# A change to a kernel

A Trainium2 kernel in Tile. Each change is traced through the code before it is run; then its result is given, and at the end why.

## The inputs

From the reference program:

~~~python
D_MODEL = 1024
BATCH = 1
SEQ = 512
DEPTH = 1
DEC_BATCH = 1
DEC_SEQ = 512
PAST_LEN = 128
PLE_DIM = 256
M_HEADS = 4
M_QK = 128
M_V = 256
M_CHUNK = 64
M_CONV = 5
A_HEADS = 8
A_NOPE = 128
A_ROPE = 64
A_V = 128
Q_LORA = 256
KV_LORA = 256
ROPE_THETA = 10000.0
Q_BLOCK = 128
D_FF = -(-(8 * D_MODEL) // (3 * 256)) * 256
EPS = 1e-6
M_QK_W = 2 * M_HEADS * M_QK
M_V_W = M_HEADS * M_V
M_GATE_W = 4 * M_HEADS
MERGE_W = 2 * D_MODEL
IN_SIZES = (M_QK_W, M_V_W, M_V_W, M_GATE_W, Q_LORA, KV_LORA, A_ROPE, MERGE_W)
IN_W = M_QK_W + 2 * M_V_W + M_GATE_W + Q_LORA + KV_LORA + A_ROPE + MERGE_W
kernel_name = "hybrid_mlstm_mla_encoder"
_drawn_inputs = setup_inputs
def setup_inputs(seed: int = 0) -> dict:
    key = jax.random.key(seed)
    ks = jax.random.split(key, 32)
    def nrm(k, shape, scale):
        return jax.random.normal(k, shape, jnp.float32) * scale
    def gain(k, shape):
        return 1.0 + 0.05 * jax.random.normal(k, shape, jnp.float32)
    i_bias = nrm(ks[10], (DEPTH, 2 * M_HEADS), 0.1)
    f_bias = 3.0 + nrm(ks[11], (DEPTH, 2 * M_HEADS), 0.5)
    return {
        "x_prompt": nrm(ks[0], (BATCH, SEQ, D_MODEL), 1.0),
        "x_sample": nrm(ks[1], (DEC_BATCH, DEC_SEQ, D_MODEL), 1.0),
        "p_prompt": nrm(ks[2], (DEPTH, BATCH, SEQ, PLE_DIM), 1.0),
        "p_sample": nrm(ks[3], (DEPTH, DEC_BATCH, DEC_SEQ, PLE_DIM), 1.0),
        "g_mix": gain(ks[4], (DEPTH, D_MODEL)),
        "w_in": nrm(ks[5], (DEPTH, D_MODEL, IN_W), D_MODEL ** -0.5),
        "b_gate": jnp.concatenate([i_bias, f_bias], axis=-1),
        "conv_w": nrm(ks[6], (DEPTH, M_CONV, M_QK_W), M_CONV ** -0.5),
        "g_mhead": gain(ks[7], (DEPTH, M_V_W)),
        "w_mo": nrm(ks[8], (DEPTH, M_V_W, D_MODEL), M_V_W ** -0.5),
        "g_q": gain(ks[9], (DEPTH, Q_LORA)),
        "w_uq": nrm(ks[12], (DEPTH, Q_LORA, A_HEADS * (A_NOPE + A_ROPE)), Q_LORA ** -0.5),
        "g_kv": gain(ks[13], (DEPTH, KV_LORA)),
        "w_ukv": nrm(ks[14], (DEPTH, KV_LORA, A_HEADS * (A_NOPE + A_V)), KV_LORA ** -0.5),
        "w_ao": nrm(ks[15], (DEPTH, A_HEADS * A_V, D_MODEL), (A_HEADS * A_V) ** -0.5),
        "w_out": nrm(ks[16], (DEPTH, D_MODEL, D_MODEL), D_MODEL ** -0.5),
        "g_ffn": gain(ks[17], (DEPTH, D_MODEL)),
        "w_gate": nrm(ks[18], (DEPTH, D_MODEL, D_FF), D_MODEL ** -0.5),
        "w_up": nrm(ks[19], (DEPTH, D_MODEL, D_FF), D_MODEL ** -0.5),
        "w_down": nrm(ks[20], (DEPTH, D_FF, D_MODEL), D_FF ** -0.5),
        "w_ple": nrm(ks[21], (DEPTH, PLE_DIM, D_MODEL), PLE_DIM ** -0.5),
        "w_ple_gate": nrm(ks[22], (DEPTH, D_MODEL, D_MODEL), D_MODEL ** -0.5),
        "g_final": gain(ks[23], (D_MODEL,)),
    }
def setup_inputs(seed=0):
    import zlib
    import numpy as np
    out = dict(_drawn_inputs(seed))
    spreads = {}
    factors = {'g_mhead': 17.293, 'g_q': 8.0, 'g_kv': 8.0, 'g_ffn': 6.006}
    for name, (base, spread) in spreads.items():
        noise = np.random.default_rng([zlib.crc32(name.encode()), seed]).standard_normal(out[name].shape)
        drawn = base * np.exp(spread * noise) if base else spread * noise
        out[name] = __import__('jax').numpy.asarray(drawn.astype(out[name].dtype))
    for name, factor in factors.items():
        out[name] = (out[name] * factor).astype(out[name].dtype)
    return out
~~~

## The kernel

This version passes the check below. Parts that the changes do not touch are left out, as marked.

~~~python
from contextlib import ExitStack
import concourse.bass as bass
import concourse.tile as tile
from concourse import mybir
from concourse._compat import with_exitstack
F32 = mybir.dt.float32
F32R = mybir.dt.float32r
I32 = mybir.dt.int32
AF = mybir.ActivationFunctionType
ALU = mybir.AluOpType
PSUM = bass.MemoryType.PSUM
DRAM = bass.MemoryType.DRAM
P = 128
T = 512
NB = T // P
G = 2
D = 1024
KD = D // P
# ... lines 19 to 26 left out
COLS = dict(
# ... lines 28 to 37 left out
for _i in range(2):
    W8[f"cq{_i}"] = 25 + _i
# ... lines 40 to 54 left out
def encoder_kernel(ctx: ExitStack, tc: tile.TileContext, a):
# ... lines 56 to 69 left out
    V, S, E, GP = (Engine(e) for e in (nc.vector, nc.scalar, nc.tensor, nc.gpsimd))
    cp = ctx.enter_context(tc.tile_pool(name="const", bufs=1))
    sm = ctx.enter_context(tc.tile_pool(name="sm", bufs=1))
    dr = ctx.enter_context(tc.tile_pool(name="dr", bufs=1, space=DRAM))
    ids = [0]
    def nm(s):
        ids[0] += 1
        return f"{s}_{ids[0]}"
    class Slots:
        def __init__(self, name, side=None, **bufs):
            self.ctx = ExitStack()
            self.pool = self.ctx.enter_context(tc.tile_pool(name=name, bufs=1, side=side, reuse_waits="tile"))
            self.bufs = bufs
        def __call__(self, tag, n, dt=F32, shape=(P, T)):
            return self.pool.tile(list(shape), dt, name=nm(n), tag=tag, bufs=self.bufs[tag])
        def close(self):
            self.ctx.close()
    WP = Slots("WP", wst=2, whi=2, wlo=2)
    EV = Slots("EV", ch=2, bk=2)
    class Banks:
        def __init__(self, name, bufs, tags):
            self.ctx = ExitStack()
            self.pool = self.ctx.enter_context(tc.tile_pool(name=name, bufs=1, space=PSUM, reuse_waits="tile"))
            self.bufs = bufs
            self.tags = {n: t for t, ns in tags.items() for n in ns.split()}
        def __call__(self, n):
            t = self.tags[n]
            return self.pool.tile([P, T], F32, name=nm(n), tag=t, bufs=self.bufs[t])
    pb = [None]
    def banks(name, bufs, **tags):
        if pb[0]:
            pb[0].ctx.close()
        pb[0] = Banks(name, bufs, tags) if name else None
    def bank(n="mm"):
        return pb[0](n)
    banks("P1", dict(mm=3, sc=2, tp=2, bc=1), mm="mm", sc="sT nm", tp="ssc tpc vtp ht", bc="rbc")
# ... lines 106 to 117 left out
    S.activation(out=first, in_=one, func=AF.Copy, scale=one)
    rcol = [cp.tile([P, 2 * NB], F32, name=f"rcol{g}") for g in range(G)]
    hg = cp.tile([P, 8], F32, name="hg")
    V.tensor_scalar(out=hg, in0=cols[:, 24:32], scalar1=0.5, scalar2=None, op0=ALU.mult)
# ... lines 122 to 140 left out
        whi, wlo = w
        bk = bank(bn)[:, tok]
# ... lines 143 to 153 left out
    def rsqrt(src, n, scale):
        w = 8 if n <= 8 else 32
        def tl(k, dt=F32, bufs=2):
            return sm.tile([P, w], dt, name=nm(k), tag=f"{k}{w}", bufs=1 if w != 8 or k in ("ri", "ru", "rv") else bufs)[:, :n]
        v = tl("rv") if w == 8 else src
        V.tensor_scalar(out=v, in0=src, scalar1=scale, scalar2=EPS, op0=ALU.mult, op1=ALU.add)
        sh = tl("ri", I32)
        V.tensor_scalar(out=sh, in0=v.bitcast(I32), scalar1=1, scalar2=None, op0=ALU.logical_shift_right)
        y0 = tl("ry", I32) if w == 8 else sh
        V.tensor_scalar(out=y0, in0=sh, scalar1=-1, scalar2=MAGIC, op0=ALU.mult, op1=ALU.add)
        y = y0.bitcast(F32)
        t = tl("rt")
        V.tensor_tensor(out=t, in0=y, in1=y, op=ALU.mult)
        V.tensor_tensor(out=t, in0=t, in1=v, op=ALU.mult)
        t2 = tl("ru")
        V.scalar_tensor_tensor(out=t2, in0=t, scalar=-10.0 / 3, in1=t, op0=ALU.add, op1=ALU.mult)
        y1 = tl("rx") if w == 8 else y
        V.scalar_tensor_tensor(out=y1, in0=t2, scalar=5.0, in1=y, op0=ALU.add, op1=ALU.mult)
        t = tl("rt")
        V.tensor_tensor(out=t, in0=y1, in1=y1, op=ALU.mult)
        V.scalar_tensor_tensor(out=t, in0=t, scalar=-27.0 / 1024, in1=v, op0=ALU.mult, op1=ALU.mult)
        y2 = tl("rw") if w == 8 else t2
        V.scalar_tensor_tensor(out=y2, in0=t, scalar=0.5625, in1=y1, op0=ALU.add, op1=ALU.mult)
        return y2
    def sumsq(pc, sqs, b0=0, nb=NB):
        for i in range(nb):
            for k, q in enumerate(sqs):
                E.matmul(
                    pc[:, 2 * i : 2 * i + 2], q[:, (b0 + i) * P : (b0 + i + 1) * P], ones[:, 0:2],
                    start=k == 0, stop=k == len(sqs) - 1,
                )
    def spread(r, diag, b0=0, nb=NB):
        rh = sm.tile([P, 8], F32R, name=nm("rh"), tag="rh", bufs=2)[:, 0 : 2 * nb]
        V.tensor_copy(out=rh, in_=r)
        rl = sm.tile([P, 8], F32, name=nm("rl"), tag="rl", bufs=2)[:, 0 : 2 * nb]
        V.tensor_tensor(out=rl, in0=r, in1=rh.bitcast(F32), op=ALU.subtract)
        bc = bank("rbc")[:, b0 * P : (b0 + nb) * P]
# ... lines 191 to 200 left out
    def spread_f32(r, b0=0, nb=NB, bn="rbc"):
        bc = bank(bn)
        for i in range(nb):
            E.matmul(
                bc[:, (b0 + i) * P : (b0 + i + 1) * P], r[:, 2 * i : 2 * i + 1].to_broadcast([P, P]), ident,
                start=True, stop=True,
            )
        return bc[:, b0 * P : (b0 + nb) * P]
    def rstd_bank(sqs, n, sl, keep=None, b0=0, nb=NB):
        pc = bank("ssc")
        sumsq(pc, sqs, b0, nb)
# ... lines 212 to 214 left out
        return spread(r, lambda: sl("tr", "diag", F32R), b0, nb)
    class SumSq:
        def __init__(self, sl, tag):
            self.sl, self.tag, self.sq = sl, tag, []
        def add(self, src, keep=False, tok=slice(0, T)):
            q = self.sl(self.tag, "sq")
            S.activation(out=q[:, tok], in_=src[:, tok], func=AF.Square)
            if self.sq and not keep:
                V.tensor_tensor(out=self.sq[0][:, tok], in0=self.sq[0][:, tok], in1=q[:, tok], op=ALU.add)
            else:
                self.sq.append(q)
        def rstd_bank(self, n, b0=0, nb=NB):
            return rstd_bank(self.sq, n, self.sl, None, b0, nb)
    def gsplit(src, gcol, sl, tag, n):
        hi = sl(tag, n + "h", F32R)
        S.activation(out=hi, in_=src, func=AF.Copy, scale=gcol)
        lo = sl(tag, n + "l", F32R)
        V.scalar_tensor_tensor(out=lo, in0=src, scalar=gcol, in1=hi.bitcast(F32), op0=ALU.mult, op1=ALU.subtract)
# ... lines 233 to 235 left out
    MC = Slots("MC", b1=2)
# ... lines 237 to 249 left out
    def raw(bk, sl=LAT):
# ... lines 251 to 256 left out
    wst, wq = (WP("wst", "wst", F32, (P, 1024)) for _ in range(2))
# ... lines 258 to 322 left out
    def hproj(w, g, out, bk=None):
        V.tensor_tensor(out=out, in0=rs1[g], in1=proj1(w, h[g]) if bk is None else bk, op=ALU.mult)
# ... lines 325 to 330 left out
        V.tensor_tensor(out=s, in0=early["gate", g], in1=rs1[g], op=ALU.mult)
        S.activation(out=s, in_=s, func=AF.Identity, bias=col("b_gate"))
# ... lines 333 to 358 left out
    V.scalar_tensor_tensor(out=u, in0=lf, scalar=-1.0, in1=lf, op0=ALU.mult, op1=ALU.min)
    S.activation(out=u, in_=u, func=AF.Exp)
    V.tensor_scalar(out=z, in0=u, scalar1=2.0, scalar2=None, op0=ALU.add)
    V.reciprocal(out=z, in_=z)
    V.tensor_tensor(out=z, in0=u, in1=z, op=ALU.mult)
    V.tensor_tensor(out=u, in0=z, in1=z, op=ALU.mult)
    V.tensor_scalar(out=q, in0=u, scalar1=1.0 / 17, scalar2=None, op0=ALU.mult)
    for n in (15, 13, 11, 9, 7, 5, 3):
        V.scalar_tensor_tensor(out=q, in0=q, scalar=1.0 / n, in1=u, op0=ALU.add, op1=ALU.mult)
    V.scalar_tensor_tensor(out=q, in0=q, scalar=1.0, in1=z, op0=ALU.add, op1=ALU.mult)
    V.tensor_scalar(out=lf, in0=lf, scalar1=0.0, scalar2=None, op0=ALU.min)
    V.scalar_tensor_tensor(out=lf, in0=q, scalar=-2.0, in1=lf, op0=ALU.mult, op1=ALU.add)
# ... lines 371 to 378 left out
        V.tensor_copy(out=dst[0:32], in_=src[0:32])
        V.tensor_copy(out=dst[32:64], in_=src[32:64, ::-1])
# ... lines 381 to 388 left out
    V.tensor_tensor_scan(out=b, data0=rmask, data1=rf, initial=0.0, op0=ALU.mult, op1=ALU.add)
    A = [row(f"A{d}") for d in range(NB)]
    V.tensor_tensor(out=A[0], in0=ri, in1=b, op=ALU.subtract)
    M = row("M")
    mprev = sm.tile([64, 4], F32, name="mprev")
# ... lines 394 to 414 left out
    V.tensor_tensor(out=em, in0=b, in1=M, op=ALU.add)
    S.activation(out=em, in_=em, func=AF.Exp, scale=-1.0)
    V.tensor_scalar(out=M, in0=M, scalar1=-1.0, scalar2=None, op0=ALU.mult)
# ... lines 418 to 435 left out
    def mlstm_proj(hd):
        qk = [[None, None] for _ in range(G)]
        for qi, nme in enumerate(["q", "k"]):
            w = w8(f"{nme}{hd}")
            ch = 4 * qi + hd
            for g in range(G):
# ... lines 442 to 444 left out
                S.activation(out=acc, in_=bk, func=AF.Copy, scale=cw[2])
# ... lines 446 to 451 left out
                S.activation(out=bk, in_=acc, func=AF.Tanh, scale=0.5)
# ... lines 453 to 456 left out
        for g in range(G):
# ... lines 458 to 471 left out
            for i in range(NB):
# ... lines 473 to 475 left out
                S.activation(out=hi_, in_=src, func=AF.Copy, scale=sc)
# ... lines 477 to 481 left out
        for g in range(G):
            (qh, ql), (kh, kl) = qk[g]
            st = []
            for j in range(NB):
# ... lines 486 to 491 left out
                S.activation(out=s, in_=bk, func=AF.Copy, scale=0.25 * P**-0.5)
# ... lines 493 to 495 left out
        for c in range(2):
            w = w8(f"o{2 * hd + c}")
            for g in range(G):
                to[g][c] = hproj(w, g, M1("to", "to"))
                S.activation(out=to[g][c], in_=to[g][c], func=AF.Tanh, scale=0.5)
                hc = hg[:, 2 * hd + c : 2 * hd + c + 1]
                S.activation(out=to[g][c], in_=to[g][c], func=AF.Identity, scale=hc, bias=hc)
        mst[hd] = (sts, va, to)
    def mlstm_chain(hd, g):
# ... lines 505 to 507 left out
        ssq = sm.tile([P, NB], F32, name=nm("ssm"), tag="ssm", bufs=2)
        dn = sm.tile([P, 2 * NB], F32, name=nm("dn"), tag="dn", bufs=2)
        rc = sm.tile([P, 2 * NB], F32, name=nm("rc"), tag="rc", bufs=2)
        for d in range(2):
            rw = 32 * d + 4 * g + hd
            b0 = EV("bk", "b0")
            nc.sync.dma_start(b0, nmd[rw : rw + 1].to_broadcast([P, T]))
            b1 = MC("b1", "b1")
            GP.tensor_tensor(
                out=b1.rearrange("p (a b) -> p a b", a=NB), in0=b0.rearrange("p (a b) -> p a b", a=NB),
# ... lines 518 to 523 left out
            for j in range(NB):
                blocks = range(j, NB) if d == 0 else range(0, j + 1)
                for n, i in enumerate(blocks):
                    src = b1 if i == j else b0
# ... lines 528 to 538 left out
            for i in range(NB):
                js = list(range(0, i + 1)) if d == 0 else list(range(i, NB))
                bk = bank("nm")[:, 0:258]
# ... lines 542 to 556 left out
                V.reciprocal(out=rc[:, e : e + 1], in_=dn[:, e : e + 1])
                if d == 0:
                    S.activation(out=hm[:, i, :], in_=bk[:, 0:256], func=AF.Copy, scale=rc[:, e : e + 1])
                else:
                    V.scalar_tensor_tensor(
                        out=hm[:, i, :], in0=bk[:, 0:256], scalar=rc[:, e : e + 1], in1=hm[:, i, :],
# ... lines 563 to 575 left out
    def lat_norms():
        pairs = [(n, gn, g) for n, gn in (("ckv", "g_kv"), ("cq", "g_q")) for g in range(G)]
# ... lines 578 to 584 left out
        ro = sm.tile([P, 32], F32, name="ro")
# ... lines 586 to 590 left out
        for j, (n, gn, g) in enumerate(pairs):
            c = slice(8 * j, 8 * j + 8)
            V.scalar_tensor_tensor(
                out=r[:, c], in0=r[:, c], scalar=SCALE if n == "cq" else 1.0, in1=rcol[g], op0=ALU.mult, op1=ALU.mult
# ... lines 595 to 609 left out
    def merge_gate(name, dst, c):
        w = w8(f"{name}{c}")
        for g in range(G):
            t = hproj(w, g, EV("bk", "tg"))
            S.activation(out=t, in_=t, func=AF.Tanh, scale=0.5)
# ... lines 615 to 621 left out
    banks("P2", dict(pj=2, sc=3, tp=2, av=1), pj="mm pj", sc="sc", tp="pt", av="av")
# ... lines 623 to 625 left out
    for n in ("cq", "ckv"):
# ... lines 627 to 649 left out
    nc.sync.dma_start(cos, a["cos"])
    sin = Q.pool.tile([P, T], F32, name="sin")
    nc.sync.dma_start(sin, a["sin"])
    def rope_steps(t, s):
        for i in range(2):
            f, o = slice(64 * i, 64 * i + 64), slice(64 - 64 * i, 128 - 64 * i)
            yield V.tensor_tensor(out=s[o], in0=t[f], in1=sin[f], op=ALU.mult)
        yield V.tensor_tensor(out=t, in0=t, in1=cos, op=ALU.mult)
        yield V.tensor_tensor(out=t, in0=t, in1=s, op=ALU.add)
    kst = []
    for g in range(G):
        gs = AX("rt", "gs")
        for i in range(4):
            nc.sync.dma_start(gs[32 * i : 32 * i + 32], gsd[g][32 * (i // 2) : 32 * (i // 2) + 32])
        for _ in rope_steps(gs, AX("rt", "rs")):
            pass
        kh = Q.pool.tile([P, T], F32R, name=f"kh{g}")
        kl = Q.pool.tile([P, T], F32R, name=f"kl{g}")
        S.copy(kh, gs)
        lo_of(kl, gs, kh)
        kst.append((kh, kl))
    halves_ = [(hd, g) for hd in range(AH) for g in range(G)]
    NU = len(halves_)
    was, wload, qn, kn, vn, vts, rots, rsteps, qst, att = ({} for _ in range(10))
    def wa_load(hd):
        wload[hd] = WP("wst", "wst", F32, (P, 1024))
        nc.sync.dma_start(wload[hd][:, 0:768], a["wa"][hd])
    QK, RO = slice(256, 768), slice(0, 256)
    def wa_hi(hd, c):
        if hd not in was:
            was[hd] = [WP(n, n, F32R, (P, 1024)) for n in ("whi", "wlo")]
        S.copy(was[hd][0][:, c], wload[hd][:, c])
    def wa_lo(hd, c):
        hi, lo = was[hd]
        lo_of(lo[:, c], wload[hd][:, c], hi[:, c])
    def wa_split(hd, c):
        wa_hi(hd, c)
        wa_lo(hd, c)
    def rot_proj(m, g):
        t, w = AX("rt", "rp"), AX("rt", "rs")
        S.copy(t, proj1(was[max(2 * m - 1, 0)], lat["cq"][g], 2, 0, "pj"))
        rots[m, g] = (t, w)
        rsteps[m, g] = rope_steps(t, w)
    def rot(m, g, n):
        for _ in range(n):
            next(rsteps[m, g])
    def rot_hi(m, g):
        t, w = rots[m, g]
        S.copy(w.bitcast(F32R), t)
    def rot_lo(m, g):
        t, w = rots[m, g]
        V.tensor_tensor(out=t.bitcast(F32R), in0=t, in1=w, op=ALU.subtract)
    def rot_put(m, g):
        t, w = rots[m, g]
        qst[m, g] = [Q("qst", "qs", F32R) for _ in range(2)]
        for i, st in enumerate(qst[m, g]):
            for b in range(4):
                f = 32 * i + 64 * (b // 2)
                nc.sync.dma_start(st.bitcast(F32)[32 * b : 32 * b + 32], (w, t)[b % 2][f : f + 32])
    def proj_hi(to, u, n, off):
        hd, g = halves_[u]
        bk = proj1(was[hd], lat[n][g], 2, off, "pj")
        hi = Q("qkv", "qh", F32R)
        S.copy(hi, bk)
        to[u] = (hi, Q("qkv", "ql", F32R), bk)
    def proj_lo(to, u):
        hi, lo, bk = to[u]
        lo_of(lo, bk, hi)
    def v_load(u):
        hd, g = halves_[u]
        vt = vts[u] = Q("vt", "avt")
        c = hd % 4 * P
        nc.sync.dma_start(vt.rearrange("p (a b) -> p a b", a=NB), vd[g][hd // 4].rearrange("a p c -> p a c")[:, :, c : c + P])
    def v_split(u):
        vn[u] = [Q("qkv", n, F32R) for n in ("vh", "vl")]
        S.copy(vn[u][0], vts[u])
        lo_of(vn[u][1], vts[u], vn[u][0], V if u == NU - 1 else GP)
    def score(u, i):
        hd, g = halves_[u]
        if i == 0:
            att[u] = dict(
                mx=sm.tile([P, NB], F32, name=nm("mx"), tag="mx", bufs=2),
                den=sm.tile([P, NB], F32, name=nm("den"), tag="den", bufs=2),
                rc=sm.tile([P, NB], F32, name=nm("rc4"), tag="rc4", bufs=1),
                bk={}, p={}, tp={},
            )
        x, c, q2 = att[u], slice(i * P, (i + 1) * P), qst[hd // 2, g][hd % 2]
        bk = x["bk"][i] = bank("sc")
        E.matmul(bk, qn[u][0][:, c], kn[u][0], start=True, stop=False)
        E.matmul(bk, qn[u][0][:, c], kn[u][1], start=False, stop=False)
        E.matmul(bk, q2[:, c], kst[g][0], start=False, stop=False)
        E.matmul(bk, q2[:, c], kst[g][1], start=False, stop=False)
        E.matmul(bk, qn[u][1][:, c], kn[u][0], start=False, stop=True)
        V.tensor_reduce(out=x["mx"][:, i : i + 1], in_=bk, axis=mybir.AxisListType.X, op=ALU.max, negate=True)
    def expo(u, i):
        x = att[u]
        p = x["p"][i] = Q("p", "p")
        S.activation(
            out=p, in_=x["bk"][i], func=AF.Exp, bias=x["mx"][:, i : i + 1], accum_out=x["den"][:, i : i + 1]
        )
# ... lines 750 to 756 stand in the diff
            x["ph"] = Q("ph", "aph", F32R, (P, NB, T))
            x["pl"] = Q("pl", "apl", F32R, (P, NB, T))
        tp = bank("pt")
        for j in range(NB):
            E.transpose(tp[:, j * P : (j + 1) * P], x["p"][i][:, j * P : (j + 1) * P], ident)
        x["tp"][i] = tp.rearrange("p (a b) -> p a b", a=NB)
        S.copy(x["ph"][:, :, i * P : (i + 1) * P], x["tp"][i])
    def turn_lo(u, i):
        x, c = att[u], slice(i * P, (i + 1) * P)
        lo_of(x["pl"][:, :, c], x["tp"][i], x["ph"][:, :, c])
    def sums_row(u):
        hd, g = halves_[u]
        x = att[u]
        tp = bank("pt")
        E.transpose(tp[0:NB, 0:P], x["rc"], ident)
        rb = x["rb"] = Q("rb", "rb")
        S.copy(rb[0:NB, 0:P], tp[0:NB, 0:P])
        GP.dma_start(rsd[g][hd], rb[0:NB, 0:P])
        GP.dma_start(rb, rsd[g][hd].rearrange("a p -> (a p)")[None, :].to_broadcast([P, T]))
    def weigh(u):
        x, (vh, vl) = att[u], vn[u]
        ob = x["ob"] = bank("av")
        for j in range(NB):
            c = slice(j * P, (j + 1) * P)
            E.matmul(ob, vh[:, c], x["ph"][:, j], start=j == 0, stop=False)
            E.matmul(ob, vl[:, c], x["ph"][:, j], start=False, stop=False)
        for j in range(NB):
            E.matmul(ob, vh[:, j * P : (j + 1) * P], x["pl"][:, j], start=False, stop=j == NB - 1)
    def weighed(u):
        hd, g = halves_[u]
        x = att[u]
        o = EV("ch", "oz")
        if u >= EVEN:
            S.copy(o, x["ob"])
        else:
            V.tensor_tensor(out=o, in0=x["ob"], in1=x["rb"], op=ALU.mult)
        GP.dma_start(ozd[g][hd], o)
    def load(src, sl=EV, tag="bk", n="ld"):
        t = sl(tag, n)
        nc.sync.dma_start(t, src)
        return t
    late = {}
    NAMES = ("P1", "P2", "P7", "P6", "P5", "Q4", "P3")
    def op(name, n, dt):
        return (H if name in ("P1", "P2", "P7", "P6") else late["OP"])("h", n, dt)
    class Ops:
        def __init__(self, raw, tmp, sums):
            self.raw, self.tmp, self.sums = raw, tmp, sums
            self.r, self.t, self.x = {}, {}, {}
        def get(self, n, k):
            if (n, k) not in self.r:
                self.r[n, k] = self.raw({"a": 0, "b": 1, "c": 0, "d": 1}[n], k + 4 * (n in "cd"))
            return self.r[n, k]
        def part(self, name, k):
            if name in ("P1", "P2", "P3"):
                return self.get({"P1": "a", "P2": "c", "P3": "d"}[name], k)
            add = self.sums(name).tensor_tensor
            if name == "P7":
                t = self.t[k] = self.tmp() or self.get("b", k)
                add(out=t, in0=self.get("b", k), in1=self.get("d", k), op=ALU.subtract)
            elif name == "P6":
                t = self.t[k]
                add(out=t, in0=t, in1=self.get("a", k), op=ALU.subtract)
            elif name == "P5":
                t = self.get("a", k)
                add(out=t, in0=t, in1=self.get("b", k), op=ALU.subtract)
            elif k in self.t:
                t = self.t[k]
                add(out=t, in0=t, in1=self.get("c", k), op=ALU.add)
            else:
                t = self.get("c", k)
                add(out=t, in0=t, in1=self.get("a", k), op=ALU.subtract)
                add(out=t, in0=t, in1=self.get("d", k), op=ALU.subtract)
            return t
        def need(self, name, ks=range(4)):
            x = self.x.setdefault(name, [])
            for k in ks:
                if len(x) == k:
                    src = self.part(name, k)
                    hi = op(name, "xh", F32R)
# ... lines 837 to 851 left out
    class Seven:
# ... lines 853 to 863 left out
        def weights(self, name):
# ... lines 865 to 867 left out
            elif name == "P2":
                src = a12
            elif name == "P7":
# ... lines 871 to 873 left out
            elif name == "P6":
                self.adds.tensor_tensor(out=a11, in0=a11, in1=a21, op=ALU.add)
                src = a11
            elif name == "P5":
                src = a21
            elif name == "Q4":
# ... lines 880 to 884 left out
        def product(self, name):
# ... lines 886 to 890 left out
            b, first = {"P1": ("b1", 1), "P6": ("b1", 0), "P5": ("b1", 0), "P3": ("b1", 0), "P2": ("b0", 1),
                        "P7": ("b2", 1), "Q4": ("b2", 0)}[name]
# ... lines 893 to 895 left out
            sk = dict(skip_group_check=True)
# ... lines 897 to 903 left out
    def chain(quads, head=False, look=4):
# ... lines 905 to 909 left out
            len(quads) - 3: ("P6", "+P1", "P5", "+P2", "Q4", "P3"),
            len(quads) - 2: ("P6", "P7", "P5", "+P1", "Q4", "P3"),
            len(quads) - 1: ("P6", "P7", "P5", "P2", "Q4", "P3"),
        }
        for i in range(1 if head else 0, len(quads)):
            for n in ends.get(i, full):
                if n[0] != "+":
                    order.append((i, n))
                elif i + 1 < len(quads):
                    order.append((i + 1, n[1:]))
        made = {}
        def make(i):
            if i not in made:
                made[i] = quads[i][1]()
        for at, (q, n) in enumerate(order):
            for i, m in order[at : at + look + 1]:
                quads[i][0].need(m)
            for i, _ in order[at : at + 2]:
                make(i)
            made[q].product(n)
    def outputs(put):
        keep = {}
        def out(name, bk):
            if name in ("P1", "P6", "P5"):
                t = late["OP"]("ev", "u")
                S.copy(t, bk["b1"])
                keep[name] = t
            if name in ("P2", "P5", "Q4"):
                t = keep[{"P2": "P1", "P5": "P5", "Q4": "P6"}[name]]
                b = bk["b0" if name == "P2" else "b2"]
                V.tensor_tensor(out=t, in0=b, in1=t, op=ALU.add if name == "P2" else ALU.subtract)
                put({"P2": (0, 0), "P5": (1, 1), "Q4": (1, 0)}[name], t)
            if name == "P3":
                put((0, 1), bk["b1"])
        return out
    evn = [0]
    def ev4(n):
        evn[0] += 1
        return EV(("ch", "bk")[evn[0] % 2], n)
    def load4(src):
        t = ev4("ld")
        nc.sync.dma_start(t, src)
        return t
    stage = [(H, "rs"), (H, "rs"), (EV, "bk"), (EV, "bk")]
    raws = [0]
    def hraw(g, k):
        raws[0] += 1
        return load(hzd[g][k], *stage[raws[0] % 4])
    hops = Ops(hraw, None, lambda n: V)
    hops.tmp = lambda: None
    z1d = [[dr.tile([P, T], F32, name=f"z1d{g}_{c}") for c in range(KD)] for g in range(G)]
    def put_z(c):
        def put(at, t):
            cc, g = c + 4 * at[0], at[1]
            m = load4(tmd[g][cc])
            V.scalar_tensor_tensor(out=m, in0=m, scalar=1.0, in1=t, op0=ALU.add, op1=ALU.mult)
            nc.sync.dma_start(z1d[g][cc], m)
        return put
    def pair(kind, c, ops, put):
        e = V if (kind, c) in (("mo", 0), ("mo", 3), ("ao", 0)) else GP
        srcs = [a["w8"][W8[f"{kind}{i}"]] for i in (c, c + 4)]
        return ops, lambda: Seven(srcs, 4, ops, outputs(put), e)
    wa_load(0)
    wa_split(0, RO)
    wa_split(0, QK)
    for g in range(G):
        rot_proj(0, g)
    for to, n, off in ((kn, "ckv", 512), (qn, "cq", 256)):
        proj_hi(to, 0, n, off)
        proj_lo(to, 0)
    for g in range(G):
        rot(0, g, 4)
        rot_hi(0, g)
        rot_lo(0, g)
        rot_put(0, g)
    for _ in range(BULK[1]):
        merge_gate(*bulk.pop(0))
    was.clear()
    v_proj(0)
    wa_load(0)
# ... lines 990 to 996 stand in the diff
    def hop_hi(n, src):
        hi, lo = op(n, "xh", F32R), op(n, "xl", F32R)
        S.copy(hi, src)
        hops.x.setdefault(n, []).append((hi, lo))
        hlo[n] = (lo, src, hi)
    def hop_lo(n):
        lo_of(*hlo[n])
    hop_load(0)
    v_load(0)
    pinned[0] = True
    for u in range(NU + 1):
        now, then, nxt, last = u < NU, u > 0, u + 1 < NU, u == NU - 1
        m, r = u // 4, u % 4
        more = m < 3
        todo_ = {}
        def fill(slot):
            for f, *args in todo_.get(slot, ()):
                f(*args)
        if now and r == 0:
            p7 = [None]
            def p7_sum():
                p7[0] = hops.part("P7", m)
            todo_ = {
                "a": [(p7_sum,)],
                "mid": [(hop_hi, "P1", hops.part("P1", m)), (hop_hi, "P2", hops.part("P2", m))],
                "d": [(hop_lo, "P1")],
                "e": [(hop_lo, "P2")],
                "late": [(lambda: hop_hi("P7", p7[0]),)],
                "f": [(hop_lo, "P7")],
            }
            if more:
                todo_["mid"].insert(0, (wa_hi, 2 * m + 1, RO))
                todo_["d"].insert(0, (wa_lo, 2 * m + 1, RO))
                todo_["end"] = [(rot_proj, m + 1, 0)]
                if m == 0:
                    todo_["late"].append((wa_hi, 1, QK))
                    todo_["f"].append((wa_lo, 1, QK))
        if more and r == 1:
            todo_ = {
                "a": [(rot, m + 1, 0, 1)],
                "b": [(rot, m + 1, 0, 1)],
                "c": [(rot, m + 1, 0, 1)],
                "d": [(rot, m + 1, 0, 1)],
                "late": [(rot_hi, m + 1, 0), (wa_hi, 2 * m + 2, QK)],
                "f": [(wa_lo, 2 * m + 2, QK)],
                "end": [(rot_proj, m + 1, 1)],
            }
        if more and r == 2:
            todo_ = {
                "a": [(rot_lo, m + 1, 0)],
                "b": [(rot, m + 1, 1, 1)],
                "c": [(rot, m + 1, 1, 1)],
                "d": [(rot, m + 1, 1, 2)],
# ... lines 1050 to 1056 stand in the diff
            def p6_lo():
                hop_lo("P6")
                if m < 3:
                    hop_load(m + 1)
            todo_ = {"a": [(p6_sum,)], "mid": [(lambda: hop_hi("P6", p6[0]),)], "d": [(p6_lo,)]}
            if more:
                todo_["b"] = [(rot_lo, m + 1, 1)]
                todo_["late"] = [(wa_hi, 2 * m + 3, QK)]
# ... lines 1065 to 1071 stand in the diff
        if then:
            odd(u - 1, 3)
        fill("a")
        if now:
            expo(u, 0)
            score(u, 1)
        if nxt and more and r in (0, 2):
            wa_load(2 * m + 2 + r // 2)
# ... lines 1080 to 1097 stand in the diff
        odd(u, 1)
        fill("mid")
        fill("d")
        if last:
# ... lines 1102 to 1137 stand in the diff
        if u == NU - 2:
            QL.close()
            X2 = Slots("X2", "right", x=16)
    pinned[0] = False
    hops.r, hops.t, hops.sums = {}, {}, lambda n: GP
    hops.raw = lambda g, k: load(hzd[g][k], X2, "x")
# ... lines 1144 to 1150 stand in the diff
            z = load4(z1d[g][cc])
            y = load(tad[g][cc], late["OP"] if c == 0 else X2, "sg" if c == 0 else "x")
            V.scalar_tensor_tensor(out=y, in0=y, scalar=1.0, in1=t, op0=ALU.add, op1=ALU.mult)
            V.tensor_tensor(out=y, in0=y, in1=z, op=ALU.add)
            yr[g][cc] = y
        return put
    oops = Ops(lambda g, k: load(ozd[g][k], X2, "x"), lambda: late["OP"]("ev", "t"), lambda n: V)
    chain(
        [pair("mo", c, hops, put_z(c)) for c in range(4)] + [pair("ao", c, oops, put_y(c)) for c in range(4)],
    )
    y = [[None] * KD for _ in range(G)]
    for g in range(G):
        for k in (0, 4, 1, 5, 2, 6, 3, 7):
            t = yr[g][k]
            hi = H("h", "yh", F32R)
            S.activation(out=hi, in_=t, func=AF.Copy, scale=0.5)
            lo = H("h", "yl", F32R)
            V.scalar_tensor_tensor(out=lo, in0=t, scalar=0.5, in1=hi.bitcast(F32), op0=ALU.mult, op1=ALU.subtract)
            y[g][k] = (hi, lo)
    OP = late["OP"]
    banks("P3", dict(mm=5, tp=1, bc=2), mm="mm", tp="ssc", bc="rbc")
    class Sl:
        def __call__(self, tag, n, dt=F32, shape=(P, T)):
            return OP("ev" if tag in ("ch", "tr") else "h", n, dt, shape)
    sl = Sl()
    x2 = [[None] * KD for _ in range(G)]
    ss = [SumSq(sl, "tr") for _ in range(G)]
    pc, r2, rs2 = {}, {}, {}
    def sums(g, b0=0, nb=NB):
        pc[g] = bank("ssc")
        sumsq(pc[g], ss[g].sq, b0, nb)
    def inv(g, nb=NB):
        r2[g] = rsqrt(pc[g][:, 0 : 2 * nb], 2 * nb, 1.0 / D)
    def hn(g, k):
        t = OP("h", "hn")
        V.scalar_tensor_tensor(out=t, in0=x2[g][k], scalar=col("g_ffn", k), in1=rs2[g], op0=ALU.mult, op1=ALU.mult)
        return t
    h2 = Ops(hn, lambda: OP("ev", "t"), lambda n: V)
    def spread2(g):
        rs2[g] = spread_f32(r2[g])
    def out_proj(g, c, w, mid=None):
        bk = proj1(w, y[g], mid=mid)
        x = load(a[f"x{g}"][c], X2, "x", "x2")
        V.tensor_tensor(out=x, in0=x, in1=bk, op=ALU.add)
        x2[g][c] = x
        ss[g].add(x)
    for c in range(KD):
        out_proj(0, c, w8(f"out{c}"))
    pp, wple = [], []
    w = w8("out0")
    for c in range(KD):
        nxt = w8(f"out{c + 1}") if c < KD - 1 else None
        pinned[0] = c == KD - 1
        out_proj(1, c, w, {0: lambda: sums(0), 1: lambda: spread2(0)}.get(c))
        w = nxt
        if c == 0:
            inv(0)
        if 2 <= c < 6:
            h2.need("P1", [c - 2])
            h2.need("P2", [c - 2])
        if c == 3:
            pp = [[split(load(a[f"p{g}"][k], OP, "ev"), OP, "h", "pl") for k in range(2)] for g in range(G)]
        if c == 5:
            st = [load(a["wple"][i // 2][:, i % 2 * T : i % 2 * T + T], OP, "ev") for i in range(4)]
            wpn[0] = 2
            wple.append(wsplit(st[0]))
    emd = [[dr.tile([P, T], F32, name=f"emd{g}_{c}") for c in range(KD)] for g in range(G)]
    todo = [(c, g) for c in range(KD) for g in range(G)]
    emn = [0]
    def em_tile():
        sl_, tag = ((OP, "sg"), (EV, "ch"), (OP, "sg"), (EV, "bk"))[emn[0] % 4]
        emn[0] += 1
        return sl_(tag, "em")
    def emb(n):
        for _ in range(n):
            c, g = todo.pop(0)
            while len(wple) < min(4, c // 2 + 2):
                i = len(wple)
                wple.append(wsplit(st[i]))
            t = em_tile()
# ... lines 1231 to 1247 left out
    banks("PF", dict(b0=2, b1=3, b2=2, sp=1), b0="b0", b1="b1", b2="b2", sp="sp")
# ... lines 1249 to 1254 left out
    def gate_up(f1, f2):
# ... lines 1256 to 1260 left out
        def up(at, t):
# ... lines 1262 to 1264 left out
            if len(ac) == 4:
# ... lines 1266 to 1271 left out
                for n, t_ in zip(NAMES, (a_, c_, t3, t2, t1, t4, d_)):
                    actd[f1, n] = dr.tile([P, T], F32, name=nm("actd"))
# ... lines 1274 to 1291 left out
    def add_to(c1, c2):
        def put(to, b, op=ALU.add):
            V.tensor_tensor(out=to, in0=to, in1=b, op=op)
        def out(name, bk):
            if name == "P1":
                put(x2[0][c1], bk["b1"])
            elif name == "P2":
                put(x2[0][c1], bk["b0"])
            elif name == "P6":
                put(x2[0][c2], bk["b1"], ALU.subtract)
            elif name == "P5":
                put(x2[1][c2], bk["b1"], ALU.subtract)
                put(x2[1][c2], bk["b2"])
            elif name == "Q4":
                put(x2[0][c2], bk["b2"])
            elif name == "P3":
                put(x2[1][c1], bk["b1"])
# ... lines 1309 to 1330 left out
    banks("P4", dict(mm=5, tp=1, bc=2), mm="mm", tp="ssc", bc="rbc")
# ... lines 1332 to 1341 left out
        bk = bank()[:, tok]
# ... lines 1343 to 1352 left out
    def embed(c, g, bk, tok=slice(0, T), bp=None, keep=False):
        bp = load(emd[g][c], OP, "h") if bp is None else bp
        t, x = sl("h", "pt")[:, tok], x2[g][c][:, tok]
        S.activation(out=t, in_=bk, func=AF.Tanh, scale=0.5)
        V.scalar_tensor_tensor(out=t, in0=t, scalar=1.0, in1=bp[:, tok], op0=ALU.add, op1=ALU.mult)
        V.scalar_tensor_tensor(out=x, in0=t, scalar=0.5, in1=x, op0=ALU.mult, op1=ALU.add)
        ss[g].add(x2[g][c], keep, tok)
    def finish(g, cs, b0=0, nb=NB):
        tok, n = slice(b0 * P, (b0 + nb) * P), nb * P
# ... lines 1362 to 1374 left out
    def scaled(g, cs, b0, nb):
        n = nb * P
        xg = WP("wst", "xg", F32, (P, 1024))[:, 0 : len(cs) * n]
        for i, c in enumerate(cs):
            S.activation(
                out=xg[:, i * n : (i + 1) * n], in_=x2[g][c][:, b0 * P : b0 * P + n], func=AF.Copy,
                scale=col("g_final", c),
            )
        return xg
    def last_out(g, cs, xg, b0, nb):
        n, k = nb * P, len(cs)
        tok = slice(b0 * P, b0 * P + n)
        x3_ = xg.rearrange("p (c t) -> p c t", c=k)
        V.tensor_tensor(out=x3_, in0=x3_, in1=rs2[g][:, None, :].to_broadcast([P, k, n]), op=ALU.mult)
        nc.sync.dma_start(a[f"out{g}"][cs[0] : cs[0] + k][:, :, tok].rearrange("c p t -> p c t"), x3_)
    def spread3(g, b0=0, nb=NB):
        rs2[g] = spread_f32(r2[g], b0, nb)
# ... lines 1392 to 1399 left out
    last, cs = None, list(range(LEAD, KD - 2))
    for s, c in enumerate(cs):
        nxt = halves(c + 1)
        bk = proj2(w, x3[1], mid=(lambda: sums(0)) if s == 0 else (lambda: spread3(0)) if s == 1 else None)
        if s == 0:
            inv(0)
        if last:
            embed(*last)
        if s >= 2:
            finish(0, [2 * s - 4, 2 * s - 3])
        last = (c, 1, bk)
        w = nxt
# ... lines 1412 to 1415 left out
    bk = [proj2(ws[0], x3[1], toks[0])]
    embed(*last)
# ... lines 1418 to 1449 left out
    banks(None, None)
LEAD = 2
# ... lines 1452 to 1455 left out
EVEN = 14
def _layout(inputs):
# ... lines 1458 to 1513 left out
    d = dict(
# ... lines 1515 to 1535 left out
~~~

## The check

Each version is built for the chip and then run in the instruction-level simulator with its race detector on. The run must end, and the outputs must be finite and agree with the reference within bounds. A version can fail by a data race, a semaphore race, a deadlock, NaN or inf, wrong values, a read of memory that it has not written, or a refusal by the build. The simulator fills memory that was never written with NaN and refuses most reads of bytes that still belong to an earlier tile. Tile gives a tile its slot at its first write; tiles of one tag take their slots in the order in which the code first writes them, while other ready work may be reordered; a deadlock over slots is found when the kernel is built.

## Change 1, to the kernel above

~~~diff
--- before.py
+++ after.py
@@ -750,7 +750,7 @@
     def even(u, i):
         x = att[u]
         V.reciprocal(out=x["rc"][:, i : i + 1], in_=x["den"][:, i : i + 1])
-        V.tensor_scalar(out=x["p"][i], in0=x["p"][i], scalar1=x["rc"][:, i : i + 1], scalar2=None, op0=ALU.mult)
+        S.activation(out=x["p"][i], in_=x["p"][i], func=AF.Copy, scale=x["rc"][:, i : i + 1])
     def turn(u, i):
         x = att[u]
         if i == 0:
@@ -990,7 +990,7 @@
     wa_split(0, QK)
     v_proj(1)
     wa_load(1)
-    hlo = {}
+    hlo, evened = {}, set()
     def hop_load(k):
         for x in "acbd":
             hops.get(x, k)
@@ -1050,7 +1050,7 @@
                 "late": [(rot_hi, m + 1, 1)],
                 "end": [(rot_put, m + 1, 0)],
             }
-        if now and r == 3:
+        if (more and r == 3) or (m == 3 and r == 1):
             p6 = [None]
             def p6_sum():
                 p6[0] = hops.part("P6", m)
@@ -1065,7 +1065,8 @@
                 todo_["f"] = [(wa_lo, 2 * m + 3, QK)]
                 todo_["end"] = [(rot_put, m + 1, 1)]
         def odd(v, i):
-            if EVEN <= v < NU:
+            if EVEN <= v < NU and (v, i) not in evened:
+                evened.add((v, i))
                 even(v, i)
         if now:
             score(u, 0)
@@ -1080,18 +1081,17 @@
         fill("b")
         if then:
             turn(u - 1, 3)
+        odd(u, 0)
         if now:
             expo(u, 1)
         if then:
             if u - 1 < EVEN:
                 V.reciprocal(out=att[u - 1]["rc"], in_=att[u - 1]["den"])
             turn_lo(u - 1, 3)
-        odd(u, 0)
         fill("c")
         if nxt:
             proj_hi(kn, u + 1, "ckv", 512)
             proj_lo(kn, u + 1)
-        if nxt:
             v_load(u + 1)
         if then and u - 1 < EVEN:
             sums_row(u - 1)
@@ -1102,36 +1102,41 @@
             score(u, 2)
         if then:
             weigh(u - 1)
-        if now:
+        if last:
+            expo(u, 2)
+            weighed(u - 1)
+            v_split(u)
+            score(u, 3)
+            odd(u, 2)
+            for i in range(NB - 1):
+                turn(u, i)
+                if i == 0:
+                    expo(u, 3)
+                    odd(u, 3)
+                turn_lo(u, i)
+        elif now:
             v_split(u)
             turn(u, 0)
-            if last:
-                expo(u, 2)
             turn_lo(u, 0)
-            score(u, 3 if last else 2)
+            score(u, 2)
             turn(u, 1)
-            expo(u, 3 if last else 2)
+            expo(u, 2)
             turn_lo(u, 1)
-        if last:
+            odd(u, 2)
+            fill("e")
+            proj_hi(qn, u + 1, "cq", 256)
+            fill("late")
+            score(u, 3)
+            proj_lo(qn, u + 1)
+            turn(u, 2)
+            expo(u, 3)
+            turn_lo(u, 2)
+            if then:
+                weighed(u - 1)
+            fill("f")
+            fill("end")
+        else:
             weighed(u - 1)
-        odd(u, 2)
-        fill("e")
-        if nxt:
-            proj_hi(qn, u + 1, "cq", 256)
-        fill("late")
-        if now and not last:
-            score(u, 3)
-        if nxt:
-            proj_lo(qn, u + 1)
-        if now:
-            turn(u, 2)
-            if not last:
-                expo(u, 3)
-            turn_lo(u, 2)
-        if then and not last:
-            weighed(u - 1)
-        fill("f")
-        fill("end")
         if u == 12:
             AX.close()
             WX = Slots("WX", "right", wst=2, s3=2, wp=1)
@@ -1144,7 +1149,7 @@
     Q.close()
     late["OP"] = Slots("OP", h=24, sg=4, ev=8)
     yr = [[None] * KD for _ in range(G)]
-    banks("PF", dict(b0=2, b1=3, b2=2, sp=1), b0="b0", b1="b1", b2="b2", sp="sp")
+    banks("PF", dict(b1=3, b0=2, b2=2, sp=1), b0="b0", b1="b1", b2="b2", sp="sp")
     def put_y(c):
         def put(at, t):
             cc, g = c + 4 * at[0], at[1]
~~~

### Trace

**Step 1. The diff, hunk by hunk.**
- `even`: the in-place scaling of `x["p"][i]` moves from VectorE to ScalarE. It touches tag `p` and `rc`.
- `evened` is a Python set.
- The P6 block for m = 3 moves from u = 15 to u = 13. It touches `hops`, `hlo` and the `h` slots.
- `odd` skips pairs already done.
- `odd(u, 0)` moves from after `turn_lo(u - 1, 3)` to before `expo(u, 1)`. It touches `rc` (tag `rc4`).
- The tail of the loop becomes three branches: last, now and else. It touches `p`, `sc`, `pt` and `av`.
- The `PF` bank dict is reordered: still 3, 2, 2 and 1 banks.

**Step 2. The new `even`.** `S.activation(out=p, in_=p, func=AF.Copy, scale=rc[:, i:i+1])` has a [P, 1] pointer scale. The Trainium skill's ScalarE page gives `func(scale * in + bias)` with a per-partition scale, and the kernel uses the same form with `scale=gcol`. `rc` column i is written by the `V.reciprocal` one line above, and Tile supplies the cross-engine wait. Legal.

**Step 3. Does every row still get evened exactly once, before its turn?** With AH = 8 and G = 2, NU = 16 and EVEN = 14.
- u = 14: row 0 after `expo(14, 0)`, row 1 after `expo(14, 1)`, row 2 after `expo(14, 2)` and before `turn(14, 2)`. Row 3 comes at u = 15 by `odd(u - 1, 3)`, before `turn(14, 3)`.
- u = 15: rows 0 and 1 as above. Row 2 follows `expo(15, 2)`, and row 3 follows `expo(15, 3)` in the i = 0 trip. At u = 16 `odd(15, 3)` finds the pair in `evened`; without the set it would scale twice. `turn(15, 3)` comes at u = 16.

The coverage is right.

**Step 4. P6 at u = 13.** m = 3 and r = 1, so `todo_` gets a, mid and d. `hops.t[3]` is the P7 sum made at u = 12 in slot a. Its `hop_hi` ("late") and `hop_lo` ("f") at u = 12 precede the in-place P6 subtract in code, so the tracked WAR holds. The P6 list receives its k = 3 entry after k = 2 (u = 11). At u = 15 `todo_` is empty, so the e, late, f and end fills left out of the last branch lose nothing. No value is lost here.

**Step 5. The tail branches.** u = 0 to 14 take the middle branch, where `nxt` is true. At u = 0 `if then` guards `weighed`. u = 15 calls `weighed(14)` after `weigh(14)`; u = 16 takes `else: weighed(15)`, also after its `weigh`. In the last branch `score(15, 3)` needs one of 3 `sc` banks, and that of score 0 is free after `expo(15, 0)`. `expo(15, 2)` before `turn(15, 0)` makes three `p` tiles live. Should `p` have only two slots, `expo(15, 2)` would await the transposes of `turn(15, 0)`, which do not need it. No cycle arises at this place.

**Step 6. The `PF` order.** Tags and counts are equal (2+3+2+1 = 8 banks), and the dict is looked up by key. Harmless.

**Step 7. `odd(u, 0)` and the tag `rc4`.** The tile is `rc=sm.tile([P, NB], F32, name=nm("rc4"), tag="rc4", bufs=1)`: a single slot, taken at the first write. Who writes it first, unit by unit?
- u = 13: `V.reciprocal(out=att[12]["rc"], ...)`, then `sums_row(12)` reads it. Its slot then frees.
- u = 14, before the change: `V.reciprocal(out=att[13]["rc"], ...)` came first and `odd(14, 0)` followed. rc(14) then waited only for the transpose in `sums_row(13)`.
- u = 14, after the change: `odd(14, 0)` now stands ahead of `if u - 1 < EVEN: V.reciprocal(out=att[u - 1]["rc"], ...)`. Since u - 1 = 13 < 14, both run. The first-write order is rc(14), then rc(13).

So rc(14) takes the only slot while rc(13) has not been written. rc(13) must wait until rc(14) is released, which needs its last accessor: `even(14, 3)`, reached at u = 15 through `odd(u - 1, 3)`.

**Step 8. Does `even(14, 3)` need anything behind rc(13)?** The code behind rc(13) is `sums_row(13)`:
`tp = bank("pt")`, then `E.transpose(tp[0:NB, 0:P], x["rc"], ident)`.
The `pt` tag's first writes in code order are turn(13,3), sums_row(13), turn(14,0), turn(14,1), turn(14,2). The transposes of `turn(14, 0)` cannot take a `pt` bank before `sums_row(13)` takes its own, and that one waits for rc(13).

`even(14, 3)` needs `expo(14, 3)`, which first writes p(14,3). The earlier tiles p(14,0), p(14,1) and p(14,2) are released only by turn(14,0), turn(14,1) and turn(14,2). With two or three `p` slots the circle closes:

rc(13) waits for release of rc(14) → `even(14, 3)` → `expo(14, 3)` → a `p` slot → `turn(14, 0)` → a `pt` bank after `sums_row(13)` → rc(13).

With two slots it already closes at `expo(14, 2)`.

**Step 9. Could reordering open it?** Other ready work may overtake, for instance the reciprocal of `even(14, 1)` past that of rc(13). That does not remove either tag order or either slot wait. The count for `p` is in a line left out. With four or more slots, all four p(14, i) would fit beside each other. The printed order points to fewer: in the steady loop at most two `p` tiles need be live (p(u-1,3) with p(u,0), or p(u,0) with p(u,1)), and the new last branch has at most three before its first turn, holding `expo(u, 3)` until after `turn(u, 0)`.

**Step 10. Other chains from `even(14, 3)`.** `den` and `mx` have two slots, so unit 14 does not wait for unit 13's. `sc` has three banks, freed by the `expo` calls. `weighed(13)` also waits for rc(13) through `rb`, but nothing before `even(14, 3)` needs the `av` bank it frees. Only the `p` and `pt` path closes the circle.

**Step 11. Weighing.** The rewrite of the tail, P6's move and the ScalarE scaling hold. The fault is the moved `odd(u, 0)` at the boundary u = 14. It inverts the first writes of rc(13) and rc(14) in a one-slot tag, and the `pt` order ties the release of the latter to the former. No race or wrong value would be met before it, since Tile guards the reuse by waiting. The forecast is a slot deadlock found at the build; the remaining doubt is the unseen count of `p` slots.

Verdict before the run: it deadlocks (chance of passing: 20 in 100).

### Result

The version deadlocked.

~~~text
DeadlockException: Deadlock detected!
Tile wst_1562_8731 (needed by I-8732, InstDMACopy from kernel.py::859) is waiting for a slot of tag 'wst' of pool 'WP' (bufs=2); all of that tag's slots are held by wst_1490_8433, wst_1533_8571.
Tile wst_1561_8729 (needed by I-8730, InstDMACopy from kernel.py::859) is waiting for a slot of tag 'wst' of pool 'WX' (bufs=2); all of that tag's slots are held by wst_1491_8435, wst_1534_8573.
Tile wp_1554_8670 (needed by I-8671, InstTensorCopy from kernel.py::849) is waiting for a slot of tag 'wp' of pool 'WX' (bufs=1); all of that tag's slots are held by wp_1515_8515.
Tile wp_1537_8593 (needed by I-8594, InstTensorCopy from kernel.py::849) is waiting for a slot of tag 'wlo' of pool 'WP' (bufs=2); all of that tag's slots are held by wlo_1361_7878, wp_1511_8491.
Tile ld_1560_8725 (needed by I-8726, InstDMACopy from kernel.py::951) is waiting for a slot of tag 'bk' of pool 'EV' (bufs=2); all of that tag's slots are held by ld_1513_8508, ld_1553_8666.
Tile wp_1535_8576 (needed by I-8577, InstTensorCopy from kernel.py::849) is waiting for a slot of tag 'whi' of pool 'WP' (bufs=2); all of that tag's slots are held by whi_1360_7877, wp_1492_8437.
Tile rc4_1406_8050 (needed by I-8202, InstReciprocal from kernel.py::66) is waiting for a slot of tag 'rc4' of pool 'sm' (bufs=1); all of that tag's slots are held by rc4_1438_8175.
If the tiles on a line above must be live at the same time, raise bufs= for their tag or give some of them another tag.
  line 1537, in kernel: with tile.TileContext(nc, schedule_with_timeline_sim=True) as tc:
~~~

## Trying a fix

Step 7, closed by step 8, found it: `rc4_1406_8050`, wanted by an `InstReciprocal`, is rc(13); `rc4_1438_8175`, the holder of the one `rc4` slot, is rc(14). Writing rc(13) ahead of `odd(u, 0)` restores the order and keeps the hoist; the other lines likely follow from this circle.

~~~diff
--- before.py
+++ after.py
@@ -1082,10 +1082,10 @@
         if then:
             turn(u - 1, 3)
+        if then and u - 1 < EVEN:
+            V.reciprocal(out=att[u - 1]["rc"], in_=att[u - 1]["den"])
         odd(u, 0)
         if now:
             expo(u, 1)
         if then:
-            if u - 1 < EVEN:
-                V.reciprocal(out=att[u - 1]["rc"], in_=att[u - 1]["den"])
             turn_lo(u - 1, 3)
         fill("c")
~~~

At u = 14 rc(13) now takes the `rc4` slot first, and rc(14) waits only for the transpose in `sums_row(13)`, whose `pt` bank follows `turn(13, 3)`. Nothing there needs unit 14's scaled rows. At u = 15 rc(14) has its last use before rc(15). No slot count grows. The remaining risk is a fault hidden so far in the rewritten last branch, with three `p` tiles before its first turn, or in the earlier P6. Chance of passing: 84 in 100.

The patched version passed the check.

The run confirms that writing rc(13) first removes the deadlock, and that no further fault shows in the new last branch or the earlier P6. It does not show by which route the release of rc(14) came to need rc(13); the patched version was not run on a chip. The patch cures the fault for the check. At u = 14 it gives up part of the hoist: `odd(u, 0)` stands early, but its reciprocal still waits for `sums_row(13)`. Returning `odd(u, 0)` behind the reciprocal would also restore the order.

## Why change 1 failed

The deciding rule is given with the check: tiles of one tag take their slots at first write, in code order. The count of one slot is printed in the code. The older kernel kept that count safe by placing `odd(u, 0)` after unit 13's reciprocal, so that a tile whose readers stood free of unit 14's rows held the slot first.

On a chip. The build stops while the instructions are being ordered, so no program exists and nothing reaches a chip.

The trace in hindsight. Step 7 decided it. The inverted first writes of step 7 are the pair on the message's `rc4` line. Step 8's route through `pt` and `p` is not confirmed: the message prints no wait for either tag, and the count of `p` slots is left out, so step 9's inference of fewer than four stays open. Step 10's claim that only this path closes the circle is not confirmed either. `pinned[0] = True` stands ahead of the loop, and the lines that use it for the engines' instructions, if any, are left out. If it keeps each engine to code order, step 9's overtaking reciprocal is ruled out: the later reciprocals of unit 14 stand behind that of rc(13) on VectorE, and the circle closes without `p` or `pt`. The patched version keeps `odd(u, 0)` ahead of `expo(u, 1)`, the new tail, P6's move and the ScalarE scaling, so what steps 2 to 6 say of them holds in the simulator.

To carry over. When a change moves the first write of a tile across another tile's first write in the same tag, list the tag's first writes over the loop's boundary trips. Where the tag has too few slots to hold both, check that a slot comes free for the tile now second without anything that needs that tile.
